# A change to a kernel

A Trainium2 kernel in raw Bass. Each change is traced through the code before it is run; then its result is given, and at the end why.

## The inputs

From the reference program:

~~~python
D_MODEL = 1024
BATCH = 1
SEQ = 512
DEPTH = 1
D_PLE = 256
HEAD_DIM = 64
ROPE_DIM = HEAD_DIM // 4
ROPE_THETA = 500000.0
N_HEADS_A = 8
N_HEADS_B = 8
WIDTH_A = N_HEADS_A * HEAD_DIM
WIDTH_B = N_HEADS_B * HEAD_DIM
N_IDX_HEADS = 8
IDX_DIM = 64
TOPK_MAX = 256
Q_BLOCK = 128
EPS = 1e-6
NEG = -1e30
SPLITS = (WIDTH_A, HEAD_DIM, HEAD_DIM, WIDTH_A,
          N_IDX_HEADS * IDX_DIM, IDX_DIM, N_IDX_HEADS,
          WIDTH_B, WIDTH_B, WIDTH_B, N_HEADS_B, WIDTH_B)
D_IN = sum(SPLITS)
DEPTH_2 = 2
GRID_W = 64
CTX_LEN = 256
D_MIX = D_MODEL
BRANCH_W = D_MIX // 2
A_HEADS = 8
A_QK = BRANCH_W // (2 * A_HEADS)
A_V = 2 * A_QK
CONV_W = 3
C_HEADS = 8
C_HEAD_DIM = BRANCH_W // C_HEADS
NA_KH = 8
NA_KW = 16
D_GROUPS = 8
D_GROUP_W = BRANCH_W // D_GROUPS
ROPE_BASE = 10000.0
N_EVEN = (DEPTH_2 + 1) // 2
N_ODD = DEPTH_2 // 2
EVEN_IN = 8 * BRANCH_W
ODD_IN = 6 * BRANCH_W
_drawn_inputs = setup_inputs
def setup_inputs(seed=0):
    out = dict(first_inputs(seed))
    for name, value in second_inputs(seed + 1).items():
        if name != "x":
            out[name + "_2"] = value
    return out
def setup_inputs(seed=0):
    import zlib
    import numpy as np
    out = dict(_drawn_inputs(seed))
    spreads = {}
    factors = {'g_post': 13.034,
     'g_ple': 17.108,
     'lam_a_2': 64.0,
     'subln_a_2': 34.301,
     'rpb_c_2': 38.17,
     'b_mod_2': 7.485,
     'norm_pre_2': 2.787,
     'norm_post_2': 3.896}
    for name, (base, spread) in spreads.items():
        noise = np.random.default_rng([zlib.crc32(name.encode()), seed]).standard_normal(out[name].shape)
        drawn = base * np.exp(spread * noise) if base else spread * noise
        out[name] = __import__('jax').numpy.asarray(drawn.astype(out[name].dtype))
    for name, factor in factors.items():
        out[name] = (out[name] * factor).astype(out[name].dtype)
    return out
~~~

## The kernel

This version passes the check below. Parts that the changes do not touch are left out, as marked.

~~~python
from contextlib import ExitStack
import numpy as np
import concourse.bass as bass
from concourse import mybir
F32 = mybir.dt.float32
F32R = mybir.dt.float32r
ALU = mybir.AluOpType
ACT = mybir.ActivationFunctionType
AX = mybir.AxisListType
P = 128
S = 512
L = 256
D = 1024
NK = D // P
ST = S // P
# ... lines 16 to 40 left out
NEAR_FROM = (0, 64, 192, 256)
# ... lines 42 to 47 left out
UNITS = {}
_n = 0
for _name, _k in STREAM:
    UNITS[_name] = list(range(_n, _n + _k))
    _n += _k
N_UNITS = _n
GRANULES = []
# ... lines 55 to 62 left out
N_GRANULES = len(GRANULES)
# ... lines 64 to 106 left out
def lay_out(a):
# ... lines 108 to 111 left out
    part = {n: w[:, o[j]:o[j + 1]] for j, n in enumerate(
        ("qa", "ka", "va", "ga", "qi", "ki", "wi", "qb", "kb", "vb", "fb", "gb"))}
# ... lines 114 to 133 left out
    stream = np.zeros((4 * N_GRANULES, P, 512), f)
# ... lines 135 to 144 left out
        stream[places] = chunks[f"mod{l}_{i}"].reshape(NK, P, 512)
    stream = np.ascontiguousarray(
# ... lines 147 to 165 left out
    for t, first in enumerate(NEAR_FROM):
        q, key = place[P * t:P * t + P, None], place[None, first:first + WINDOW]
# ... lines 168 to 181 left out
class Attention:
# ... lines 183 to 188 left out
    def next_preps(self, i):
        length = 4 if self.maps == 2 else 2 * self.tiles
        group, at = divmod(i, length)
        at -= 1 if self.maps == 2 else 2
        return (group + 1, at) if at in (0, 1) and (group + 1) * length < self.steps else None
def build(nc, dram, out):
    with ExitStack() as ctx:
# ... lines 196 to 200 left out
        XH, XL = (sb(n, [P, NK, S], F32R) for n in ("x_high", "x_low"))
        CH, CL = (sb(n, [P, NK, L], F32R) for n in ("ctx_high", "ctx_low"))
# ... lines 203 to 205 left out
        BH, BL = (sb(n, [P, 4, S], F32R) for n in ("b_high", "b_low"))
        B_BOTH = nc.alloc_sbuf_tensor_at("b_both", [P, 8 * S], dtype=F32R, offset=nc.sbuf_base - 4 * 8 * S)
        KH, KL = (sb(n, [P, 4, S + L], F32R) for n in ("k_high", "k_low"))
        QM = sb("q_masked", [P, 4, 2, S], F32R)
        WH, WL = (sb(n, [P, ROOM, 512], F32R) for n in ("w_high", "w_low"))
        RAW = sb("w_raw", [P, 2, 4, 512])
# ... lines 212 to 229 left out
        CHA, CLA = (t[:, :, :].rearrange("p (a two) n -> p a (two n)", two=2) for t in (CH, CL))
# ... lines 231 to 244 left out
        bank_full = [sem(f"bank_full{b}") for b in range(8)]
        bank_free = [sem(f"bank_free{b}") for b in range(8)]
        raw_in = [sem(f"raw_in{s}") for s in range(2)]
        w_hi, w_lo, w_used = sem("w_hi"), sem("w_lo"), sem("w_used")
        named = {}
        def sig(name):
            if name not in named:
                named[name] = sem(name)
            return named[name]
        def tile_in(t):
            return sig(f"x_in{t}" if t < ST else f"ctx_in{t - ST}")
        before, begun, tile_norm = {}, {}, {}
# ... lines 257 to 277 left out
        PLACE, before_in_place = {}, {}
# ... lines 279 to 288 left out
        fills, count, turn = {}, [0] * 8, {}
        unit_done = {}
        fed, ended = {"i": [], "ab": [], "n": [], "e": []}, {}
        closed, closed_at = [], {}
        def filled(eng, key):
            b, n = fills[key]
            eng.wait_ge(bank_full[b], n + 1)
# ... lines 296 to 299 left out
        def frees(ins, key):
            ins.then_inc(bank_free[fills[key][0]], 1)
# ... lines 302 to 318 left out
        PREPS = {}
# ... lines 320 to 329 left out
        def place_before(name, p):
            p, first = p - 4, PREPS["n"] if name == "n" else 0
# ... lines 332 to 437 left out
        N_G = arena(10240, 4, S)
        N_ROW = GROW[:, :, :].rearrange("p a n -> p (a n)")
        N_BROW, N_NROW = (MA[:, 2 * n:2 * n + 2, :].rearrange("p a n -> p (a n)") for n in range(2))
        N_O = arena(8192, ST, D)
        N_X = arena(3072, 3, D)
        gate_row = lambda layer, i: (MROW if layer else GROW)[:, i % 2, :]
        PAIR_BIAS = lambda h: N_B[:, 4 * (h % 2):4 * (h % 2) + 4, :].rearrange("p t n -> p (t n)")
        qm_last = {}
        IDENT_R, CAUSAL_R, HEAD_R = MASKR[:, 0:P], MASKR[:, P:2 * P], MASKR[:, 2 * P:]
        @block.tensor
        def _(pe):
            def open_bank(key, b):
                fills[key] = (b, count[b])
                if count[b]:
                    pe.wait_ge(bank_free[b], count[b])
                if b in tied:
                    pe.wait_ge(*tied.pop(b))
                count[b] += 1
                return BANK[b]
            def open_two(key, b):
                open_bank(key, b)
                if count[b + 1]:
                    pe.wait_ge(bank_free[b + 1], count[b + 1])
                tied[b + 1] = (bank_free[b], count[b])
                return PS[:, 512 * b:512 * b + 1024]
# ... lines 463 to 466 left out
            def next_bank(key):
                n = turn[pool[0]] = turn.get(pool[0], -1) + 1
                return open_bank(key, pool[0][n % len(pool[0])])
            def fills_bank(mm, key):
                mm.then_inc(bank_full[fills[key][0]], 1)
            used, tied, unit_read = [0], {}, set()
            by_k = lambda hi, lo, n: [(hi[:, k, :], lo[:, k, :]) for k in range(n)]
            X, C, B, CA = (by_k(*p) for p in ((XH, XL, NK), (CH, CL, NK), (BH, BL, 4), (CHA, CLA, 4)))
# ... lines 475 to 477 left out
            def tiles(chunk, k, x, c=None, part="xc"):
                units, spec = UNITS[chunk], SPEC[chunk]
                u = units[k]
                pe.wait_ge(w_hi, u + 1)
                pe.wait_ge(w_lo, u + 1)
                wh, wl = PLACE[u]
                mine = [i for i, s in enumerate(spec) if s[0][-1] in part or ("x" in part and s[0][-1] != "c")]
                gives_back = part == "xc" or u in unit_read
                unit_read.add(u)
                for i in mine:
# ... lines 488 to 490 left out
                    first, last = kk == 0, kk == len(units) * len(spec) // n_tiles - 1
                    acc = next_bank(key) if first else BANK[fills[key][0]]
                    hi, lo = (c if kind.endswith("c") else x)[kk]
                    if kind == "fc":
                        one, two = slice(a, a + P), slice(a + P, b)
                        for n, (w, r) in enumerate(((wh, hi), (wh, lo), (wl, hi))):
                            pe.matmul(acc[:, 0:L], w[:, one], r, start=(first and n == 0), stop=False)
                        passes = ((wh[:, two], hi), (wh[:, two], lo), (wl[:, two], hi))
# ... lines 499 to 502 left out
                    else:
                        rows = slice(P * j, P * j + P)
# ... lines 505 to 510 left out
                    if last:
                        fills_bank(mm, key)
                        bk, n = fills[key]
                        if i == mine[-1] and gives_back:
                            unit_done[u] = (bank_full[bk], n + 1)
                    elif i == mine[-1] and gives_back:
                        used[0] += 1
                        mm.then_inc(w_used, 1)
                        unit_done[u] = (w_used, used[0])
                    yield
            def slim(chunk):
                units = UNITS[chunk]
                for part, x in enumerate((X, C)):
                    key = (chunk, part)
                    acc = open_bank(key, 6 + part)
                    for k in range(NK):
                        u = units[k // 4]
                        pe.wait_ge(w_hi, u + 1)
                        pe.wait_ge(w_lo, u + 1)
                        w = slice(P * (k % 4), P * (k % 4) + P)
                        wh, wl = (t[:, w] for t in PLACE[u])
                        hi, lo = x[k]
                        o = acc[:, 0:hi.shape[-1]]
                        for n, (l, r) in enumerate(((wh, hi), (wh, lo), (wl, hi))):
                            mm = pe.matmul(o, l, r, start=k == 0 and n == 0, stop=k == NK - 1 and n == 2)
                        if k == NK - 1:
                            fills_bank(mm, key)
                            closed.append(key)
                            if part:
                                unit_done[u] = (bank_full[fills[key][0]], fills[key][1] + 1)
                        elif part and k == 3:
                            used[0] += 1
                            mm.then_inc(w_used, 1)
                            unit_done[u] = (w_used, used[0])
# ... lines 545 to 548 left out
            def stream(*chunks):
                for chunk in chunks:
                    for k in range(len(UNITS[chunk])):
                        yield from tiles(chunk, k, X)
            def feed(phase, pieces, n):
                before = set(unit_done)
                for _ in range(n):
                    next(pieces, None)
                new = set(unit_done) - before
                fed[phase].append(max(new) if new else (fed[phase] or [-1])[-1])
                for chunk, units in UNITS.items():
                    if units[-1] in new:
                        ended[chunk] = (phase, len(fed[phase]) - 1)
                while closed:
                    closed_at[closed.pop(0)] = (phase, len(fed[phase]) - 1)
            def modulate(layer, i, half):
                g = GRANULE["m", (layer, i), half]
                pe.wait_ge(raw_in[g % 2], 16 * (g // 2 + 1))
                key = (f"mod{layer}_{i}", 0)
                acc = BANK[fills[key][0]] if half else next_bank(key)
                for j in range(4):
                    mm = pe.matmul(acc[32 * j:32 * j + 32, :], MX[:, 4 * half + j, :], RAW[:, g % 2, j, :],
                                   start=half == 0, stop=half == 1)
                if half:
                    fills_bank(mm, key)
                else:
                    mm.then_inc(sig("mod_half"), 1)
            def modulate_whole(layer, i, bank):
                key = (f"mod{layer}_{i}", 0)
                acc = open_bank(key, bank)
                for half in range(2):
                    g = GRANULE["m", (layer, i), half]
                    pe.wait_ge(raw_in[g % 2], 16 * (g // 2 + 1))
                    for j in range(4):
                        mm = pe.matmul(acc[32 * j:32 * j + 32, :], MX[:, 4 * half + j, :], RAW[:, g % 2, j, :],
                                       start=half == 0, stop=half == 1)
                    if not half:
                        mm.then_inc(sig("mod_half"), 1)
                fills_bank(mm, key)
            def turn_row(layer, i, acc):
# ... lines 589 to 592 left out
                fills_bank(mm, ("modT", layer, i))
            def turn_due():
                while due:
                    layer, i = due.pop()
                    turn_row(layer, i, next_bank(("modT", layer, i)))
            def gemm(chunk, x, c=None, ready=None, midway=None, part="xc"):
                n = len(UNITS[chunk])
                for k in range(n):
# ... lines 601 to 604 left out
                        modulate(*GUEST[chunk], int(k > 1))
                    if k == min(3, n - 2):
                        turn_due()
                    if k == 5 and midway:
# ... lines 609 to 642 stand in the diff
                    for t in range(tiles):
                        mm = pe.transpose(acc[:, P * t:P * t + P], src[t][:, P * k:P * k + P], ident)
                    fills_bank(mm, (name, k))
            def turn_pairs(name, src, pairs=range(NK // 2)):
                for p in pairs:
                    acc = next_bank((name, p))
# ... lines 649 to 652 left out
                    fills_bank(mm, (name, p))
            def score_pair(keys, banks, prep, t, kh, kl, more=()):
                pe.wait_ge(sig("qm"), prep + 1)
                qh, ql = (q[:, P * t:P * t + P] for q in query_place(prep))
                accs = [open_bank(key, bank)[:, 0:kh.shape[-1]] for key, bank in zip(keys, banks)]
                passes = [(qh, kh), (ql, kh), (qh, kl)]
                for n, (q, k) in enumerate(passes):
                    for hh, acc in enumerate(accs):
                        rows = half_of(hh)
                        mm = pe.matmul(acc, q[rows, :], k[rows, :], start=n == 0, stop=not more and n == 2)
                        if not more and n == 2:
                            fills_bank(mm, keys[hh])
                qm_last[prep] = keys[-1]
                return accs
            pe.wait_ge(sig("ident_in"), 16)
            accs = [next_bank(("xT", k)) for k in range(NK)]
            for t in range(ST):
                pe.wait_ge(sig("xn"), t + 1)
                for k in range(NK):
                    mm = pe.transpose(accs[k][:, P * t:P * t + P], A_X[:, t, P * k:P * k + P], ident)
                    if t == ST - 1:
                        fills_bank(mm, ("xT", k))
            gemm("keys", X, ready=turned("xT"))
            gemm("qi", X)
            unit("qa", 0, X)
            unit("qa", 1, X)
# ... lines 679 to 681 left out
            acc = next_bank(("vw", 0))
            for t in range(ST):
                mm = pe.transpose(acc[:, P * t:P * t + P], A_KF[:, 1, P * t:P * t + P], ident)
            fills_bank(mm, ("vw", 0))
            pool[0] = ALL
            for k in range(2, NK):
                unit("qa", k, X)
            pe.wait_ge(sig("ki_split"), 2)
            pool[0] = UPPER
            pieces, n_pieces = stream("qb", "kb"), 2 * 4 * NK
            for first in range(0, len(INDEX), 4):
                for i in (first, first + 2):
# ... lines 694 to 707 left out
            def score_both(s):
# ... lines 709 to 721 left out
                accs = score_pair(keys, (s % 3, (s + 1) % 3), prep_of(name, pr), t, kh, kl, more=name == "b")
                if name == "b":
                    for hh, acc in enumerate(accs):
                        rows, head = slice(64 * hh, 64 * hh + 40), 2 * pr + hh
                        pe.matmul(acc, HEAD_R[rows, head:head + 1].broadcast_to((40, P)), CT[rows, 0:w],
                                  start=False, stop=False)
                    for hh, acc in enumerate(accs):
                        fills_bank(pe.matmul(acc[:, P * t:w], IDENT_R, CAUSAL_R, start=False, stop=True), keys[hh])
            def turn_both(s):
# ... lines 731 to 733 left out
                acc = open_bank(key, 3 + s % 2)
                for kt in range(ATT[name].tile(i) + 1):
                    mm = pe.transpose(acc[:, P * kt:P * kt + P], A_P[:, i % 4, P * kt:P * kt + P], ident)
                fills_bank(mm, key)
            def values_both(n):
# ... lines 739 to 746 left out
                acc = open_bank(key, 5)
# ... lines 748 to 753 left out
                fills_bank(mm, key)
            pool[0] = LAST
            pieces = stream(*NARROW)
# ... lines 757 to 766 left out
            gemm("mb0", X)
            gemm("mb1", X)
# ... lines 769 to 771 left out
            def turn_input(k):
                if k == 3:
                    pe.wait_ge(sig("p_in"), 16 * ST)
                    turns("pT", ST, M_PIN, range(2))
# ... lines 776 to 782 stand in the diff
                def ready(k):
                    if k in (1, 2):
                        pool[0] = turning
                        turns(name, ST, src, range(2 * k + 2, 2 * k + 4))
                        pool[0] = summing
                    done(k)
# ... lines 789 to 793 left out
            gemm("pg0", X, ready=behind("x1T", rows_of(M_X), (4, 5), pool[0], turned("x1T")))
# ... lines 795 to 803 left out
            by_tiles("pg1", X, last_pair)
            def gate_rows(layer, parts=(4, 5)):
                for i in parts:
                    consumed(pe, (f"mod{layer}_{i}", 0))
                    for v in range(2 - layer):
                        key = ("modG", layer, i, v)
                        acc = next_bank(key)
                        fills_bank(pe.matmul(acc[:, :], SEL[:, 2 + P * v:2 + P * v + P], gate_row(layer, i),
                                             start=True, stop=True), key)
            pe.wait_ge(sig("cT_lo"), NK // 2)
            pool[0] = (5, 7)
            for k in range(NK):
                unit("e_q", k, X, C, "c")
            pool[0] = (4, 6)
            for k in range(4):
                unit("e_k", k, X, C, "c")
# ... lines 820 to 823 left out
            for k in range(4, NK):
                unit("e_k", k, X, C, "c")
            pool[0] = (5, 7, 1, 2)
            gemm("e_q", X, C, ready=behind("x2T", G_XN, (3, 0), pool[0], split("x2T_lo")), part="x")
            pool[0] = (3, 0, 4, 6)
            gemm("e_k", X, C, part="x")
            for k in range(NK):
                pool[0] = (5, 7, 1, 2, 4, 6)
                unit("e_v", k, X, C)
            pool[0] = ALL
            def score_even(s):
                x, pr, t, hh = EVEN[s]
                w, head, c = keys_of(s), 2 * pr + hh, P * t if x else S + P * t
                for kind in "kq":
# ... lines 838 to 844 stand in the diff
                        mm = pe.matmul(acc[:, c0:c1], q, k[:, c0:c1], start=True, stop=True)
                    fills_bank(mm, key)
            def turn_even(s, c):
                pe.wait_ge(sig("e_p"), s + 1)
                key = ("e", "T", s, c)
                acc = open_bank(key, 4)
                for kt in range(c, min(keys_of(s) // P, c + 4)):
                    mm = pe.transpose(acc[:, P * (kt - c):P * (kt - c) + P], map_place(s, 0)[:, P * kt:P * kt + P], ident)
                fills_bank(mm, key)
            def values_even(d):
# ... lines 855 to 862 left out
                acc = open_bank(key, 5)
# ... lines 864 to 868 left out
                fills_bank(mm, key)
            pieces, n = (piece for chunk in SLIM for piece in slim(chunk)), len(EVEN)
            for s in range(n):
# ... lines 872 to 882 left out
                if s in TURN_AFTER:
                    turn_row(*TURN_AFTER[s], open_bank(("modT", *TURN_AFTER[s]), 5))
            pool[0] = APART_E
            turn_even(n - 3, 0)
            unit("gc", 0, X, C)
            turn_even(n - 3, 4)
            unit("gc", 1, X, C)
            turn_even(n - 2, 0)
            values_even(n // 2 - 2)
            unit("gc", 2, X, C)
            turn_even(n - 2, 4)
            unit("gc", 3, X, C)
            turn_even(n - 1, 0)
            unit("gc", 4, X, C)
            turn_even(n - 1, 4)
            for k in range(5, NK):
                unit("gc", k, X, C)
                if k == 5:
                    values_even(n // 2 - 1)
                if k >= 5:
                    for i in range(2 * (k - 5), 2 * (k - 5) + 2):
                        pe.wait_ge(sig("sq"), i + 1)
                        key = ("ms", SIX[i])
                        acc = open_bank(key, 4 + i % 2)
                        fills_bank(pe.matmul(acc[:, :], square("ones_blk"), E_SQ[:, SIX[i], :], start=True, stop=True), key)
            pool[0] = GATED
            for _ in zip(tiles("e_ga", 0, X, C), tiles("e_ga", 1, X, C)):
# ... lines 910 to 913 left out
            for k in range(2, NK):
                unit("e_ga", k, X, C)
                if k == 4:
                    pool[0] = MEANS
                    gate_rows(0, (5,))
                    pool[0] = GATED
            mixed = [(BH[:, k, :], BL[:, k, :]) for k in range(4)] + X[:4]
            mixed_c = [(KH[:, k, 0:L], KL[:, k, 0:L]) for k in range(4)] + C[:4]
# ... lines 922 to 928 stand in the diff
            pool[0] = (5, 4)
            for k in range(4):
                unit("eo1", k, mixed, mixed_c, "c")
            pe.wait_ge(sig("x3n"), ST)
# ... lines 933 to 935 left out
            for k in range(4, NK):
                unit("eo1", k, mixed, mixed_c, "c")
# ... lines 938 to 943 left out
            gemm("n_q", X, ready=behind("x3T", G_X3N, (2, 6), pool[0], split("x3T_lo")), midway=turn_context)
            pe.wait_ge(sig("c3T_lo"), NK // 2)
            pool[0] = (5, 4, 2, 6, 3, 7, 0)
            gemm("n_k", X, C)
            pool[0] = (1, 5, 4, 2, 6, 3)
            gemm("n_v", X, C)
# ... lines 950 to 952 left out
            def score_near(d):
# ... lines 954 to 956 left out
                accs = [open_bank(key, 2 * (d % 2) + hh) for hh, key in enumerate(keys)]
                qh, ql = (q[:, P * t:P * t + P] for q in query_place(prep_of("n", pr)))
                first = NEAR_FROM[t]
                parts = ((slice(0, WINDOW), slice(first, first + WINDOW)), (slice(WINDOW, WINDOW + L), slice(S, S + L)))
                for out, of in parts:
                    kh, kl = KH[:, pr, of], KL[:, pr, of]
                    for n, (q, k) in enumerate(((qh, kh), (ql, kh), (qh, kl))):
                        for hh, acc in enumerate(accs):
                            rows = half_of(hh)
                            mm = pe.matmul(acc[:, out], q[rows, :], k[rows, :], start=n == 0, stop=n == 2)
                            if out.start and n == 2:
                                fills_bank(mm, keys[hh])
# ... lines 969 to 972 left out
            def turn_near(s):
                pe.wait_ge(sig("n_p"), s + 1)
                key, p = ("n", "T", s), N_P[s % 4]
                acc = open_bank(key, 4)
                for n in range(4):
                    mm = pe.transpose(acc[:, P * n:P * n + P], p[:, P * n:P * n + P], ident)
                fills_bank(mm, key)
            def values_near(d):
# ... lines 981 to 989 left out
                acc = open_bank(key, 5)
                for n, v in enumerate(near_values(t)):
# ... lines 992 to 995 left out
                fills_bank(mm, key)
            pool[0] = LAST
            steps = ATT["n"].steps
            pieces, n_pieces, n_feeds = stream("gn0", "gn1", "gd0", "gd1"), 4 * 4 * 4, steps + 2
# ... lines 1000 to 1009 left out
            gemm("ud", X)
            gate_rows(1)
            gemm("dft", B, ready=turned("ud"))
            for j in range(4):
                consumed(pe, ("dft", j))
                acc = next_bank(("fmix", j))
                pe.matmul(acc[:, 0:HALF + 1], square("dft_c"), N_F[:, j, 0:HALF + 1], start=True, stop=True)
                fills_bank(pe.matmul(acc[:, HALF + 1:S], square("dft_s"), N_F[:, j, HALF + 1:S], start=True, stop=True),
# ... lines 1018 to 1034 stand in the diff
        def _(pool):
# ... lines 1036 to 1042 stand in the diff
                                       PLACE[u][0].bitcast(F32), ALU.subtract).then_inc(w_lo, 1)
            def low_query(name, pr):
                p = prep_of(name, pr)
                high, out = query_place(p)
                pool.wait_ge(sig("qm_hi"), p + 1)
# ... lines 1048 to 1054 left out
            for s in range(len(BOTH)):
                if s % 8 == 2 and s // 8 < 7:
                    group = s // 8 + 1
                    low_query("ab"[group // 4], group % 4)
# ... lines 1059 to 1082 left out
        columns_of = lambda rows, t: rows.rearrange("(r c) n -> c r n", c=COLUMNS)[16 * t:16 * t + 16]
        @block.sync
        def _(sp):
            for t in range(ST):
                sp.dma_start(A_X[:, t, :], dram["x"][P * t:P * t + P, :]).then_inc(sig(f"x_in{t}"), 16)
            def stacked(kind, head):
# ... lines 1089 to 1091 left out
                for m in range(2):
                    for n, part in enumerate(parts):
# ... lines 1094 to 1099 left out
            def stacks(step):
                if step < 0:
                    consumed(sp, ("e_k", 4))
                    sp.wait_ge(sig("ke_lo"), 1)
                    sp.wait_ge(sig("q_low"), 1)
# ... lines 1105 to 1108 left out
                if step == 1:
                    consumed(sp, ("e_k", 5))
                    sp.wait_ge(sig("ke_lo"), 4)
                    sp.wait_ge(sig("q_low"), 4)
# ... lines 1113 to 1117 left out
                if step == PAIR_STEPS + 1:
# ... lines 1119 to 1121 left out
                    for hh in range(2):
                        sp.wait_ge(sig(f"k_stacked{hh}"), 96 * 3)
                    stacked("q", 5)
                if step == 2 * PAIR_STEPS - 1:
                    for hh in range(2):
                        sp.wait_ge(sig(f"q_stacked{hh}"), 96 * 3)
# ... lines 1128 to 1130 left out
            def swap(chunk, src, out):
                for at in (0, 64):
                    for a, b in ((0, 8), (8, 0)):
                        sp.dma_start(out[at + a:at + a + 8], src[at + b:at + b + 8]).then_inc(sig(f"{chunk}_swapped"), 16)
            STACK_STEPS = (-1, 1, PAIR_STEPS - 2, PAIR_STEPS + 1, 2 * PAIR_STEPS - 1)
            made = 0
            def split_in(u):
                if u <= UNITS["ub_0"][-1]:
                    return 0
                return min([f // 2 + 1 for f, last in enumerate(fed["e"]) if last + ROOM >= u], default=len(EVEN))
# ... lines 1141 to 1144 left out
            for g in range(N_GRANULES):
# ... lines 1146 to 1149 left out
                if g == 2:
                    sp.dma_start(SQC[:, 1:, :], dram["squares"][1:].rearrange("a p n -> p a n")).then_inc(sig("consts_in"), 16)
                    sp.dma_start(SEL[:, :], dram["sel"]).then_inc(sig("consts_in"), 16)
                    sp.dma_start(LAM[:, :], dram["lam"].broadcast_to((P, P))).then_inc(sig("consts_in"), 16)
                    sp.dma_start(TAB[:, :, :], dram["tables"][0:2].rearrange("a p n -> p a n")).then_inc(sig("tab_a_in"), 16)
                if g == granule_of(UNITS["qi"][0]) + 2:
                    sp.wait_ge(sig("swap_clear"), 1)
                    consumed(sp, ("keys", 0))
                    swap("keys", A_KF[:, 0, :], K_SWAPPED)
                if g == granule_of(UNITS["qa"][0]) + 2:
                    sp.wait_ge(sig("ct_hi"), 2)
                    sp.wait_ge(sig("ct_lo"), 2)
                    for j in range(4):
                        consumed(sp, ("qi", j))
                    swap("qi", A_QI, A_SWAPPED)
                if g == granule_of(UNITS["qb"][0]) + 2:
                    sp.wait_ge(sig("rope_a_out"), 5)
                    for j in range(4):
                        consumed(sp, ("qa", j))
                    swap("qa", A_QA, A_SWAPPED)
                if g >= 2 and GRANULES[g - 2][0] == "w":
                    done = 4 * (GRANULES[g - 2][1] + 1)
                    sp.wait_ge(w_hi, done)
                    sp.wait_ge(w_lo, done)
                elif g >= 2:
                    _, mod, half = GRANULES[g - 2]
                    if half:
# ... lines 1177 to 1182 stand in the diff
                for c in range(2 if t < ST - 1 else 1):
                    part = slice(512 * c, 512 * c + 512)
                    sp.wait_ge(sig("x4"), 2 * t + c + 1)
                    sp.dma_start(columns_of(out, t)[:, :, part], N_O[:, t, part]).then_inc(sig("stored"), 16)
        scr = lambda c, n=1: SM[:, c:c + n]
        @block.scalar
        def _(act):
            at = [0]
            def high(upto):
# ... lines 1192 to 1198 stand in the diff
                    act.copy(PLACE[u][0], RAW[:, g % 2, u % 4, :]).then_inc(w_hi, 1)
                    at[0] += 1
            def ahead(chunk):
                high(UNITS[chunk][-1] + ROOM - 1)
            def link(ins):
# ... lines 1204 to 1207 left out
            def rms(name, n, src, ready, junk, c=SSQ, each=False):
                squares_summed, b = stage("squares_summed", name, n)
                for t in range(n):
# ... lines 1211 to 1214 left out
                    if each:
                        root_made, r = stage("root_made", name, n)
                        act.wait_ge(squares_summed, b + t + 1)
                        act.activation(scr(c + t), scr(c + t), ACT.Sqrt, bias=col("eps"), scale=1.0 / D)\
# ... lines 1219 to 1223 left out
                act.activation(scr(c, n), scr(c, n), ACT.Sqrt, bias=col("eps"), scale=1.0 / D)\
                   .then_inc(root_made, 1)
            def norm_tile(name, t, src, c):
# ... lines 1227 to 1229 left out
                act.activation(scr(c + t), scr(c + t), ACT.Sqrt, bias=col("eps"), scale=1.0 / D)\
# ... lines 1231 to 1258 left out
            act.dma_start(COLS[:, :], dram["cols"]).then_inc(sig("cols_in"), 16)
            act.dma_start(ident, dram["squares"][0]).then_inc(sig("ident_in"), 16)
# ... lines 1261 to 1293 left out
            for c, q, scale in (("qi", A_QI, 1.0), ("qa", A_QA, -0.125)):
# ... lines 1295 to 1301 left out
                if c == "qi":
                    high(UNITS["qa"][5])
                    act.wait_ge(sig("rope_a_out"), 1)
                    for i, own in KEY_HALVES:
                        for rows in (own, half_of(1) if own == half_of(0) else half_of(0)):
                            act.copy(BH[rows, i, :], A_KF[own, 0, :]).then_inc(sig("ki_hi"), 1)
# ... lines 1308 to 1385 left out
            for s in range(len(BOTH) + 8):
# ... lines 1387 to 1397 left out
                if s % 8 == 1 and s // 8 < 7:
                    group = s // 8 + 1
                    (prep_a if group < 4 else prep_b)(group % 4)
            for t in range(ST):
                act.dma_start(M_PIN[t], dram["p"][P * t:P * t + P, :]).then_inc(sig("p_in"), 16)
# ... lines 1403 to 1439 left out
            high(UNITS["wo1"][3])
            act.wait_ge(sig("mrg_lo"), 8)
            for t in range(ST):
                act.dma_start(M_X[:, t, :], dram["x"][P * t:P * t + P, :]).then_inc(sig(f"x_in{t}"), 16)
            for r, v in enumerate((M_GPOST, M_GPLE)):
                act.dma_start(v, dram["rows"][r:r + 1, :].broadcast_to((P, D))).then_inc(sig("norm_rows_in"), 16)
            high(UNITS["wo1"][6])
# ... lines 1447 to 1449 left out
            high(UNITS["wo1"][-1])
            for t in range(ST):
                consumed(act, ("wo0", t))
                consumed(act, ("wo1", t))
# ... lines 1454 to 1456 left out
            for c in range(2):
                if c:
                    act.wait_ge(sig("x1"), ST)
                    for t in range(LT):
                        act.dma_start(G_CX[:, t, :], dram["ctx"][P * t:P * t + P, :]).then_inc(sig(f"ctx_in{t}"), 16)
# ... lines 1462 to 1465 left out
            for k in range(NK):
# ... lines 1467 to 1471 left out
            def affine_pairs(name):
                for p in range(NK // 2):
# ... lines 1474 to 1487 left out
            high(UNITS["pg1"][-1])
            affine_pairs("cT")
            for t in range(ST):
# ... lines 1491 to 1496 stand in the diff
                act.wait_ge(sig("ge"), 5 + t)
                norm_tile("e", t, M_E[t], 4)
            high(UNITS["e_k"][5])
# ... lines 1500 to 1504 left out
            def affine_split(name, halfway):
                for k in range(NK):
# ... lines 1507 to 1510 left out
            for t in range(ST):
                act.dma_start(dram["x2"][P * t:P * t + P, :], M_X[:, t, :]).then_inc(sig("x2_out"), 16)
            act.dma_start(TAB[:, :, :], dram["tables"][2:4].rearrange("a p n -> p a n")).then_inc(sig("tab_e_in"), 16)
# ... lines 1514 to 1539 left out
            def exps_even(s, m):
# ... lines 1541 to 1546 left out
                b = fills[key][0]
# ... lines 1548 to 1601 left out
            act.dma_start(E_BROW, dram["rows"][4:5, :].broadcast_to((P, D))).then_inc(sig("gate_rows0_in"), 16)
            act.dma_start(E_NROW, dram["rows"][2:3, :].broadcast_to((P, D))).then_inc(sig("gate_rows0_in"), 16)
# ... lines 1604 to 1648 left out
            def x3_ready(t):
                act.wait_ge(sig("x3"), t + 1)
                act.dma_start(dram["x3"][P * t:P * t + P, :], E_O[:, t, :]).then_inc(sig("x3_out"), 16)
# ... lines 1652 to 1677 left out
            for h in range(2):
                act.dma_start(PAIR_BIAS(h), dram["bias"][h]).then_inc(sig(f"bias_in{h}"), 16)
# ... lines 1680 to 1684 left out
            for i in range(6):
                ps = filled(act, ("n_k", i))
                p = 2 * (i - 4)
                hi, k = (KH[:, i, 0:S], ps) if i < 4 else (KH[:, p:p + 2, S:S + L], pair(ps))
                act.copy(hi, k).then_inc(sig("nk_hi"), 1)
# ... lines 1690 to 1698 left out
            def exps_n(i, t):
# ... lines 1700 to 1704 left out
                if t == ST - 1 and i // (2 * ST) + 1 < HEADS // 2:
                    h = 2 * (i // (2 * ST)) + hh
                    act.dma_start(PAIR_BIAS(h), dram["bias"][h + 2]).then_inc(sig(f"bias_in{hh}"), 16)
# ... lines 1708 to 1758 left out
            act.dma_start(N_BROW, dram["rows"][5:6, :].broadcast_to((P, D))).then_inc(sig("gate_rows1_in"), 16)
            act.dma_start(N_NROW, dram["rows"][3:4, :].broadcast_to((P, D))).then_inc(sig("gate_rows1_in"), 16)
# ... lines 1761 to 1778 left out
            for t in range(3):
                act.dma_start(N_X[:, t, :], columns_of(dram["x3"], t)).then_inc(sig(f"x_in{t}"), 16)
            act.dma_start(N_QT[:, 0:2, :].rearrange("p a n -> p (a n)"), columns_of(dram["x3"], 3)).then_inc(sig("x_in3"), 16)
            high(UNITS["oo1"][-1])
# ... lines 1783 to 1787 left out
            act.activation(scr(95), scr(95), ACT.Sqrt)
            for t in range(ST):
                ps = filled(act, ("oo1", t))
                act.activation(M_JUNK[:, 0:512], ps[:, :], ACT.Square, accum_out=scr(8 + t)).then_inc(sig("out_squared"), 1)
                act.wait_ge(sig("out_squared"), ST + t + 1)
# ... lines 1793 to 1799 stand in the diff
            def link(ins):
                dve_step[0] += 1
                ins.then_inc(sig("dve_step"), 1)
                dve.wait_ge(sig("dve_step"), dve_step[0])
# ... lines 1804 to 1832 left out
            def low(out, x, hi, hi_name, n):
                dve.wait_ge(sig(hi_name), n)
                return dve.tensor_tensor(out, x, hi.bitcast(F32), ALU.subtract)
# ... lines 1836 to 1844 left out
            for k in range(NK):
# ... lines 1846 to 1857 left out
            dve.tensor_reduce(scr(80, 2), lam4[:, :, 0, :], AX.X, ALU.add).then_inc(sig("lam_dot"), 1)
# ... lines 1859 to 2042 left out
            for c, name, q, g, hi, lo in (("ga", "oa", A_QA, GA, BH, BL), ("gb", "ob", A_QB, GB, CHA, CLA)):
# ... lines 2044 to 2048 left out
                for j in range(4):
                    dve.wait_ge(sig(f"{name}_g"), j + 1)
                    low(lo[:, j, :], q[:, j, :], hi[:, j, :], f"{name}_hi", j + 1).then_inc(sig(f"{name}_lo"), 1)
# ... lines 2052 to 2074 left out
                frees(dve.tensor_copy(M_O[:, t, 512:1024], ps[:, :]), ("wo1", t))
# ... lines 2076 to 2373 left out
INPUTS = ("stream", "x", "ctx", "p", "cols", "rows", "squares", "tables", "sel", "lam", "bias")
def kernel(**inputs):
# ... lines 2376 to 2379 left out
    dram = {n: nc.dram_tensor(n, arrays[n].shape, F32, kind="ExternalInput").ap() for n in INPUTS}
    for n in ("x2", "x3"):
        dram[n] = nc.dram_tensor(n + "_kept", (S, D), F32, kind="Internal").ap()
# ... lines 2383 to 2386 left out
~~~

## The check

Each version is built for the chip and then run in the instruction-level simulator with its race detector on. The run must end, and the outputs must be finite and agree with the reference within bounds. A version can fail by a data race, a semaphore race, a deadlock, NaN or inf, wrong values, a read of memory that it has not written, or a refusal by the build. The simulator fills memory that was never written with NaN and refuses most reads of bytes that still belong to an earlier tile. The race detector takes semaphore waits and drains, with what follows from them, as order. Queue order serves between TensorE's matmuls and transposes, except in the row-tile case below; on another engine it does not order a compute instruction's write after an earlier compute instruction's read, whatever the distance. It also counts as data races, when nothing orders them, two engines on one PSUM bank and 32-partition quadrant, reads included; two matmuls from different row tiles of one tiling mode into one bank and quadrant; and two Pool instructions in which different Q7 cores both read or both write the same 16 partitions, the cores being counted from each operand's start partition. A wait on an engine's compute instruction covers its earlier compute instructions. Most reads of SBUF or PSUM bytes last written under another tensor's name are refused, padding included.

## Change 1, to the kernel above

~~~diff
--- before.py
+++ after.py
@@ -609,34 +609,36 @@
                         midway()
                 if chunk in GUEST and GUEST[chunk][1] < 4:
                     due.append(GUEST[chunk])
-            def by_tiles(chunk, x, after=None, gives_back=True):
+            def by_tiles(chunk, x, after=None, gives_back=True, together=1):
                 units = UNITS[chunk]
-                for t in range(ST):
-                    rows = slice(P * t, P * t + P)
-                    acc = next_bank((chunk, t))
-                    ks = [*range(4, NK), *range(4)] if t == ST - 1 else range(NK)
+                for first in [0, *range(together, ST)]:
+                    group = range(together) if first == 0 else (first,)
+                    accs = {t: next_bank((chunk, t)) for t in group}
+                    ks = [*range(4, NK), *range(4)] if ST - 1 in group else range(NK)
                     for k in ks:
                         u = units[k]
-                        if t == 0:
+                        if first == 0:
                             pe.wait_ge(w_hi, u + 1)
                             pe.wait_ge(w_lo, u + 1)
                             unit_read.add(u)
                         (hi, lo), (wh, wl) = x[k], PLACE[u]
-                        for n, (l, w) in enumerate(((hi, wh), (hi, wl), (lo, wh))):
-                            mm = pe.matmul(acc[:, :], l[:, rows], w, start=k == ks[0] and n == 0,
-                                           stop=k == ks[-1] and n == 2)
-                        if k == ks[-1]:
-                            fills_bank(mm, (chunk, t))
-                            bk, n = fills[chunk, t]
-                            done = (bank_full[bk], n + 1)
-                        elif t == ST - 1 and gives_back:
-                            used[0] += 1
-                            mm.then_inc(w_used, 1)
-                            done = (w_used, used[0])
-                        if t == ST - 1 and gives_back:
-                            unit_done[u] = done
+                        for t in group:
+                            rows = slice(P * t, P * t + P)
+                            for n, (l, w) in enumerate(((hi, wh), (hi, wl), (lo, wh))):
+                                mm = pe.matmul(accs[t][:, :], l[:, rows], w, start=k == ks[0] and n == 0,
+                                               stop=k == ks[-1] and n == 2)
+                            if k == ks[-1]:
+                                fills_bank(mm, (chunk, t))
+                                bk, n = fills[chunk, t]
+                                done = (bank_full[bk], n + 1)
+                            elif t == ST - 1 and gives_back:
+                                used[0] += 1
+                                mm.then_inc(w_used, 1)
+                                done = (w_used, used[0])
+                            if t == ST - 1 and gives_back:
+                                unit_done[u] = done
                     if after:
-                        after(t)
+                        after(first)
             def turns(name, tiles, src, ks):
                 for k in ks:
                     acc = next_bank((name, k))
@@ -776,7 +778,7 @@
                     turn[ALL] -= 2
             gemm("bb1", CA, ready=turn_input)
             gemm("wo0", X, ready=split("mrg_lo"))
-            by_tiles("wo1", X)
+            by_tiles("wo1", X, together=2)
             gemm("ple0", B, ready=turned("pT"))
             gemm("ple1", B)
             def behind(name, src, turning, summing, done):
@@ -838,7 +840,7 @@
                     pe.wait_ge(sig(f"{kind}_stacked{hh}"), 96 * (pr + 1))
                 for m in range(2):
                     key = ("e", "S", s, m)
-                    acc = (open_two if x else open_bank)(key, 2 * m)
+                    acc = open_two(key, 2 * m) if x else open_bank(key, 2 * m + s % 2)
                     q, k = stack("q", head, m)[0:96, c:c + P], stack("k", head, m)[0:96]
                     for c0 in range(0, w, 512):
                         c1 = min(c0 + 512, w)
@@ -922,7 +924,7 @@
             pool[0] = (3, 7, 4, 5, 6)
             gemm("eo0", mixed, mixed_c, ready=lambda k: pe.wait_ge(sig("mix_lo"), 3 * (k // 2) + 3), part="x")
             pool[0] = (0, 1, 2, 6, 4)
-            by_tiles("eo1", mixed, lambda t: turn_due(), gives_back=False)
+            by_tiles("eo1", mixed, lambda t: turn_due(), gives_back=False, together=2)
             pool[0] = (3, 7)
             for k in range(NK):
                 unit("eo0", k, mixed, mixed_c, "c")
@@ -1018,17 +1020,7 @@
                            ("fmix", j))
             mixed = [(KH[:, k, 0:S], KL[:, k, 0:S]) for k in range(4)] + X[4:]
             gemm("oo0", mixed, ready=split("nix_lo"))
-            for t in range(ST):
-                rows = slice(P * t, P * t + P)
-                acc = next_bank(("oo1", t))
-                for k, u in enumerate(UNITS["oo1"]):
-                    if t == 0:
-                        pe.wait_ge(w_hi, u + 1)
-                        pe.wait_ge(w_lo, u + 1)
-                    (hi, lo), (wh, wl) = mixed[k], PLACE[u]
-                    for n, (l, w) in enumerate(((hi, wh), (hi, wl), (lo, wh))):
-                        mm = pe.matmul(acc[:, :], l[:, rows], w, start=k == 0 and n == 0, stop=k == NK - 1 and n == 2)
-                fills_bank(mm, ("oo1", t))
+            by_tiles("oo1", mixed, gives_back=False, together=2)
         SSQ, NEGMAX, ROWSUM, RINV, TOP8 = 0, 16, 24, 32, 40
         QUERIES = {"a": A_QA, "b": A_QB, "n": N_QT}
         @block.gpsimd
@@ -1036,7 +1028,9 @@
             def low_weights(first, last):
                 for u in range(first, last + 1):
                     g = granule_of(u)
-                    if u % 4 == 0:
+                    if u == 0:
+                        pool.wait_ge(sig("stored"), 16)
+                    elif u % 4 == 0 or u == 1:
                         pool.wait_ge(raw_in[g % 2], 16 * (g // 2 + 1))
                     pool.wait_ge(w_hi, u + 1)
                     pool.tensor_tensor(PLACE[u][1], RAW[:, g % 2, u % 4, :],
@@ -1177,6 +1171,11 @@
                         filled(sp, ("mod%d_%d" % mod, 0))
                     else:
                         sp.wait_ge(sig("mod_half"), MODS.index(mod) + 1)
+                if g == 0:
+                    sp.dma_start(RAW[:, 0, 0, :], dram["stream"][0][:, 0:512]).then_inc(sig("stored"), 16)
+                    sp.dma_start(RAW[:, 0, 1:4, :].rearrange("p a n -> p (a n)"),
+                                 dram["stream"][0][:, 512:]).then_inc(raw_in[0], 16)
+                    continue
                 sp.dma_start(RAW[:, g % 2, :, :].rearrange("p a n -> p (a n)"),
                              dram["stream"][g]).then_inc(raw_in[g % 2], 16)
             for t in range(ST):
@@ -1192,7 +1191,9 @@
                 while at[0] <= min(upto, N_UNITS - 1):
                     u = at[0]
                     g = granule_of(u)
-                    if u % 4 == 0:
+                    if u == 0:
+                        act.wait_ge(sig("stored"), 16)
+                    elif u % 4 == 0 or u == 1:
                         act.wait_ge(raw_in[g % 2], 16 * (g // 2 + 1))
                     if before_in_place[u] is not None:
                         act.wait_ge(*unit_done[before_in_place[u]])
@@ -1491,6 +1492,7 @@
                 if t == 3:
                     high(UNITS["e_k"][0])
                 gate_out(4 + t)
+                act.activation(scr(95), scr(95), ACT.Sqrt)
                 if t:
                     x2_squared(t - 1)
                 high(UNITS["e_q"][min(3 * t + 1, 7)] if t < 3 else UNITS["e_k"][3])
@@ -1793,7 +1795,7 @@
                 act.activation(scr(8 + t), scr(8 + t), ACT.Sqrt, bias=scr(SSQ + t), scale=1.0 / D).then_inc(sig("out_root"), 1)
             act.wait_ge(sig("x4"), 2 * ST)
             act.dma_start(columns_of(out, ST - 1)[:, :, 512:], N_O[:, ST - 1, 512:]).then_inc(sig("stored"), 16)
-            act.wait_ge(sig("stored"), 2 * 16 * ST)
+            act.wait_ge(sig("stored"), 16 + 2 * 16 * ST)
         @block.vector
         def _(dve):
             dve_step = [0]
~~~

### Trace

1. Hunks in diff order.
 - `by_tiles` gains `together`. Group 0 opens `together` banks and runs k outside t, and `after` receives `first`.
 - `wo1` uses `together=2`.
 - `score_even`: non-x steps open bank `2 * m + s % 2`, so banks 0/1 and 2/3.
 - `eo1` uses `together=2`, which moves `turn_due`.
 - The hand-written `oo1` loop becomes `by_tiles(..., gives_back=False, together=2)`.
 - `low_weights` and `high`: unit 0 waits on `stored` 16, unit 1 on `raw_in[0]`.
 - SP: granule 0 becomes two DMAs, one to `stored` and one to `raw_in[0]`, then `continue`.
 - ACT: an extra Sqrt on `scr(95)` in a four-trip loop.
 - The final `stored` wait rises by 16.

2. `by_tiles` with together=1, the `pg1` case. `[0, *range(1, 4)]` is 0,1,2,3 and the groups are (0,), (1,), (2,), (3,). k order, flags and `after` arguments match the old ones, so `last_pair` sees the same t.

3. With together=2 the list is [0, 2, 3] and the groups are (0,1), (2,), (3,).
 - First trip: banks for t=0 and t=1 open, then for k=0 PE waits `w_hi`, `w_lo` at u+1 and issues three matmuls into each bank.
 - start is set at k=0, n=0 once per bank, and stop at k=7, n=2. The two accumulations are in different banks, so one start cannot clear the other's written-bits.
 - At k=7 both `fills_bank` calls fire, t=0 first.
 - Last trip, t=3: ks = 4..7,0..3, start at k=4, stop at k=3.

4. Do units still go back correctly? `unit_done[u]` is set only for t=3, in order 4,5,6,7,0,1,2 through `w_used` and 3 through `bank_full`, exactly as before. In group (0,1) the variable `done` is assigned at k=7 and unused. `elif t == ST - 1` cannot hold there. For `eo1`, `unit_read.add(u)` still runs at first == 0, so the later "c" pass has `gives_back` true.

5. Can opening bank t=1 early deadlock? Its previous holder would have to be freed only after tile 0 is full.
 - `wo1`: `turn[ALL] -= 2` just before suggests the eight-bank pool. With eight banks the previous holder of tile 1's bank lies eight turns back, beyond the four `wo0` tiles.
 - ACT's `high(UNITS["wo1"][-1])` is issued before `consumed(act, ("wo1", t))`, so the weights do not wait for `wo1`'s output tiles there.

6. `eo1`: pool (0,1,2,6,4).
 - If the tuple is fresh, t0=0 and t1=1; with one due entry modT=2, t2=6, t3=4. The old sequence was t0=0, modT=1, t1=2, t2=6, t3=4.
 - `eo0` used (3,7,4,5,6), so banks 0 and 1 hold no `eo0` tile. t3 meets bank 4 in both versions.
 - modT comes later, but neither tile 0 nor tile 1 needs modT to be computed, and their banks do not wait for its consumer.

7. `oo1`: `mixed` has eight pairs, `UNITS["oo1"]` eight units. Rotating k for t=3 only reorders an fp32 sum. All weight units were waited for in group 0, so tile 3 starting at k=4 is covered. No later unit needs `unit_done` from it; the old loop set none either. The pool in force is set in lines left out. A five-bank pool, with `oo0` tiles held in PSUM until the `oo1` root is made, would hang. Nothing printed shows such a pool.

8. `score_even`. Does bank 1 opened alone respect a preceding two-bank score? `open_two` sets `tied[1] = (bank_free[0], count[0])` after the increment. The next `open_bank(key, 1)` waits its own count and then pops that tie, so the x map spilling into bank 1 has been freed. In the other direction, `open_two` waits `bank_free[0]` and `bank_free[1]`. The same holds for 2 and 3.

9. Width: for non-x steps one bank must hold w columns. The old form was also a single `open_bank`, so w ≤ 512. Matmul targets `acc[:, c0:c1]` stay inside the bank.

10. Does the reader follow the move? `exps_even` has `b = fills[key][0]`, taken from the key, and `filled`/`frees` use `fills` too. The tail runs `turn_even(n - 1, 4)`, whose loop is empty unless keys exceed 512, so the last steps are x steps on both banks as before. The units after the loop therefore meet the same late holders.

11. A thinner order: PE may now score step s+1 while step s is unread. PE writes only PSUM there, and both banks carry their own semaphores. Row-maximum or probability slots that leaned on the single bank lie in omitted lines, so no failure can be drawn from them.

12. Granule 0 split: slot 0 unit 0 gets columns 0:512 and slots 1..3 get 512:2048. Together these are the 2048 columns of the former DMA. Shapes are [128,512] to [128,512] and [128,1536] to [128,1536].

13. Waits: ACT and Pool for u=0 wait `stored` ≥ 16, and u=1 waits `raw_in[0]` ≥ 16*(0//2+1) = 16. u=2,3 follow on each queue. Granule 2 adds to `raw_in[0]` only after `w_hi` and `w_lo` ≥ 4, so its value 32 is unchanged and the overwrite is ordered. A full 16 means all data has landed, as the Trainium skill's "DMA: Bandwidth & Descriptors" states.

14. Can another `stored` increment meet the early wait of 16? The output stores wait on `x4`, which follows all weights including unit 0, so both early waits have passed. Total: SP stores 2+2+2+1 = 7, ACT 1, first load 1, giving 9*16 = 144. The final wait is 16 + 128 = 144. It matches.

15. The `continue` skips only the old DMA, which was the loop's last statement. Work for g == 0 above it still runs.

16. Extra Sqrt on `scr(95)`. Queue order alone does not order trip 1's write after trip 0's read. Between them stands `norm_tile("e", t, ...)`, whose Sqrt reads the accumulated `scr(c + t)`. The deciding lines 1227-1229 are omitted, but `rms` shows the form: `act.wait_ge(squares_summed, b + t + 1)` before the Sqrt. A wait on ACT's own later square covers the earlier dummy.

17. Is column 95 written before this earlier read? The first writer is among omitted lines. The kept dummy near `oo1` already reads this column, so some writer exists, though its place is unprinted. Sqrt of a finite non-negative value stays finite, and nothing printed but the dummies themselves uses the result.

18. Weighing: counts, ties and bank accumulations all close. The riskiest new access is a non-x score in bank 1 or 3 after a two-bank map, closed by `pe.wait_ge(*tied.pop(b))`. The leftover risks are the unprinted pool for `oo1`, the slot order in the even phase and the first write of column 95. The forecast is that the version passes.

Verdict before the run: it passes the check (chance of passing: 77 in 100).

### Result

The version passed the check. It also gave the right result on a Trainium2 chip.

## Why change 1 passed

A near version failed with a semaphore race:

~~~text
SemaphoreRace: Pool (I-9014) waits for semaphore $116 raw_in0 >= 16, which can be met by SP (I-9820) (incremented it to 16) and also by SP (I-9823) (incremented it to 64): on hardware the wait may pass after either.
~~~

From that version to this one (the hunks that bear on the fault; 3 others are left out):

~~~diff
--- before.py
+++ after.py
@@ -443,5 +443,4 @@
         gate_row = lambda layer, i: (MROW if layer else GROW)[:, i % 2, :]
         PAIR_BIAS = lambda h: N_B[:, 4 * (h % 2):4 * (h % 2) + 4, :].rearrange("p t n -> p (t n)")
-        landed = lambda g, part=3: 16 * (part + 1) if g == 0 else 16 * (g // 2 + (1 if g % 2 else 4))
         qm_last = {}
         IDENT_R, CAUSAL_R, HEAD_R = MASKR[:, 0:P], MASKR[:, P:2 * P], MASKR[:, 2 * P:]
@@ -1030,6 +1029,8 @@
                 for u in range(first, last + 1):
                     g = granule_of(u)
-                    if u % 4 == 0 or g == 0:
-                        pool.wait_ge(raw_in[g % 2], landed(g, u % 4))
+                    if u == 0:
+                        pool.wait_ge(sig("stored"), 16)
+                    elif u % 4 == 0 or u == 1:
+                        pool.wait_ge(raw_in[g % 2], 16 * (g // 2 + 1))
                     pool.wait_ge(w_hi, u + 1)
                     pool.tensor_tensor(PLACE[u][1], RAW[:, g % 2, u % 4, :],
@@ -1172,6 +1173,7 @@
                         sp.wait_ge(sig("mod_half"), MODS.index(mod) + 1)
                 if g == 0:
-                    for n in range(4):
-                        sp.dma_start(RAW[:, 0, n, :], dram["stream"][0][:, 512 * n:512 * n + 512]).then_inc(raw_in[0], 16)
+                    sp.dma_start(RAW[:, 0, 0, :], dram["stream"][0][:, 0:512]).then_inc(sig("stored"), 16)
+                    sp.dma_start(RAW[:, 0, 1:4, :].rearrange("p a n -> p (a n)"),
+                                 dram["stream"][0][:, 512:]).then_inc(raw_in[0], 16)
                     continue
                 sp.dma_start(RAW[:, g % 2, :, :].rearrange("p a n -> p (a n)"),
@@ -1190,6 +1192,8 @@
                     u = at[0]
                     g = granule_of(u)
-                    if u % 4 == 0 or g == 0:
-                        act.wait_ge(raw_in[g % 2], landed(g, u % 4))
+                    if u == 0:
+                        act.wait_ge(sig("stored"), 16)
+                    elif u % 4 == 0 or u == 1:
+                        act.wait_ge(raw_in[g % 2], 16 * (g // 2 + 1))
                     if before_in_place[u] is not None:
                         act.wait_ge(*unit_done[before_in_place[u]])
~~~

The easiest place to break was the split of granule 0 into separately awaited loads. A count identifies a load only if nothing else in flight can supply it. In the near version SP issued four loads with `.then_inc(raw_in[0], 16)` and no wait between them, while Pool and ACT waited for `landed(g, u % 4)`: 16, 32, 48, 64. DMAs on one queue do not finish in order, and each 16 is made of increments from separate engines. So `raw_in0 >= 16` can be reached by a later load; the message names I-9820 and also I-9823, likely the first and fourth loads. Pool could then read a slot that had not landed.

The passing version puts unit 0 alone on `sig("stored")` and the other three slots in one DMA on `raw_in[0]`. The output stores that also raise `stored` wait on `x4`, long after both early waits. Granule 2 adds to `raw_in[0]` only after `sp.wait_ge(w_hi, done)` and `sp.wait_ge(w_lo, done)` with `done` 4, so the count 16 has one source. The rule is in the Trainium skill, "DMA: Bandwidth & Descriptors": one semaphore per in-flight slot. The message reports an increment that is ordered neither after the wait nor after the increments that the wait counted. The near version on a chip: not run.

The trace in hindsight. Steps 13 and 14 decided it: one load behind each early wait, and later increments held back by `w_hi`/`w_lo` and by `x4`. The recount agrees: 7 + 1 + 1 = 9 increments of 16 make 144, equal to 16 + 2*16*4. The last step ranked the bank 1/3 score as riskiest; the near run shows the shared load count was at least as exposed. Steps 5, 6, 7, 11, 16 and 17 rested on left-out lines or a guess: pools, map slots, the wait inside `norm_tile`, the first write of column 95. The simulator pass closes these for its checks, and the chip run gave the right result.

To carry over. When one load is split into several awaited pieces, check that no two DMAs in flight raise the same semaphore unless the wait counts both; give each awaited piece its own, and check that any later user of a borrowed semaphore is ordered after the early wait or after the increments that the wait counted.
